# A change to a kernel

A Trainium2 kernel in Tile. Each change is traced through the code before it is run; then its result is given, and at the end why.

## The inputs

From the reference program:

~~~python
D_MODEL = 2048
BATCH = 1
SEQ = 256
DEPTH = 1
MIX_WIDTH = D_MODEL
HEAD_DIM = 128
ATTN_WIDTH = MIX_WIDTH // 2
ATTN_HEADS = ATTN_WIDTH // HEAD_DIM
POOL_WIDTH = MIX_WIDTH - ATTN_WIDTH
POOL_WINDOWS = (2, 4, 8, 16)
POOL_GROUPS = len(POOL_WINDOWS)
POOL_GROUP_WIDTH = POOL_WIDTH // POOL_GROUPS
IN_WIDTH = 3 * ATTN_WIDTH + POOL_WIDTH
MOBA_BLOCK = 256
MOBA_TOPK = 3
Q_CHUNK = 64
REL_BUCKETS = 32
REL_MAX_DIST = 1024
D_FF = 256 * ((8 * D_MODEL // 3 + 255) // 256)
CONV_WIDTH = 3
EPS = 1e-6
NEG = -1e30
kernel_name = 'hybrid_moba_pool_convffn'
_drawn_inputs = setup_inputs
def setup_inputs(seed: int = 0) -> dict:
    key = jax.random.key(seed)
    ks = jax.random.split(key, 16)
    f32 = jnp.float32
    nrm = lambda k, shape, s: jax.random.normal(k, shape, f32) * s
    return {
        'x': nrm(ks[0], (BATCH, SEQ, D_MODEL), 1.0),
        'attn_norm_g': 1.0 + nrm(ks[1], (DEPTH, D_MODEL), 0.02),
        'w_in': nrm(ks[2], (DEPTH, D_MODEL, IN_WIDTH), D_MODEL ** -0.5),
        'q_norm_g': 1.0 + nrm(ks[3], (DEPTH, HEAD_DIM), 0.02),
        'k_norm_g': 1.0 + nrm(ks[4], (DEPTH, HEAD_DIM), 0.02),
        'rel_bias': nrm(ks[5], (ATTN_HEADS, REL_BUCKETS), 0.5),
        'pool_w': nrm(ks[6], (DEPTH, POOL_GROUPS, POOL_GROUP_WIDTH, POOL_GROUP_WIDTH), POOL_GROUP_WIDTH ** -0.5),
        'pool_scale': 1.0 + nrm(ks[7], (DEPTH, POOL_WIDTH), 0.1),
        'w_out': nrm(ks[8], (DEPTH, MIX_WIDTH, D_MODEL), MIX_WIDTH ** -0.5),
        'ffn_norm_g': 1.0 + nrm(ks[9], (DEPTH, D_MODEL), 0.02),
        'w_up': nrm(ks[10], (DEPTH, D_MODEL, 2 * D_FF), D_MODEL ** -0.5),
        'conv_w': nrm(ks[11], (DEPTH, CONV_WIDTH, 2 * D_FF), CONV_WIDTH ** -0.5),
        'conv_b': nrm(ks[12], (DEPTH, 2 * D_FF), 0.01),
        'w_down': nrm(ks[13], (DEPTH, D_FF, D_MODEL), D_FF ** -0.5),
    }
def setup_inputs(seed=0):
    import zlib
    import numpy as np
    out = dict(_drawn_inputs(seed))
    spreads = {}
    factors = {'attn_norm_g': 4.403, 'q_norm_g': 8.0, 'k_norm_g': 8.0, 'ffn_norm_g': 4.177, 'conv_b': 8.0}
    for name, (base, spread) in spreads.items():
        noise = np.random.default_rng([zlib.crc32(name.encode()), seed]).standard_normal(out[name].shape)
        drawn = base * np.exp(spread * noise) if base else spread * noise
        out[name] = __import__('jax').numpy.asarray(drawn.astype(out[name].dtype))
    for name, factor in factors.items():
        out[name] = (out[name] * factor).astype(out[name].dtype)
    return out
~~~

## The kernel

This version passes the check below. Parts that the changes do not touch are left out, as marked.

~~~python
from contextlib import ExitStack
import numpy as np
import concourse.bass as bass
import concourse.tile as tile
from concourse import mybir
from concourse._compat import with_exitstack
F32 = mybir.dt.float32
F32R = mybir.dt.float32r
AF = mybir.ActivationFunctionType
OP = mybir.AluOpType
AX = mybir.AxisListType
P = 128
D = 2048
S = 256
NT = S // P
HD = 128
NH = 8
KT = D // P
DFF = 5632
NF = DFF // P
WINDOWS = (2, 4, 8, 16)
EPS = 1e-6
NEG = -1e30
L = 384
CH = 2048
HALF = CH // 2
AHEAD = 5
FROM = 36
AFTER_DOWN = (97, 145)
RAWS = 4
C_FFN, C_PS, C_QG, C_KG, C_CW, C_CB = 0, 16, 24, 25, 26, 26 + 3 * 2 * NF
NPAR = C_CB + 2 * NF
OK = (0, 4, 12, 8)
WOFF = ((32, 32), (16, 36))
THIRDS = ((0, 8), (8, 16), (16, 22))
SEVEN = 2 * (((1, 2, 3, 4, 5, 6), (1, 2, 3, 4, 5, 6, 7)),) + (((0, 1, 2, 3, 4), (0, 1, 2, 3)),)
EARLY = (37, 38, 40, 42, 44)
PLACES = ((2, 2.5, 3, 3.5, 4, 4.5, 5, 6, 6.5), (0, 0.5, 1, 1.5, 2, 2.5, 3, 4, 4.5, 5, 6, 6.5), (0, 0.5, 1, 1.5, 2, 2.5, 3, 3.5, 4))
def out_order(blocks, pools):
    a, b, *rest = blocks
    return [a[0], a[1], pools[0], b[0], pools[1], b[1], *a[2:], *b[2:]] + [h for c in rest for h in c]
def down_order(size, sevens, nb):
    return [*sevens, *(j for j in range(size) if j not in sevens)] if nb else list(range(size))
def plan():
    rows = [(k, i) for i, k in enumerate(24 * ["tok"] + 25 * ["feat"])]
    makes, t = list(EARLY), 0
    for (g0, g1), sevens, places in zip(THIRDS, SEVEN, PLACES):
        c = rows[-1][1] + 1
        makes += [len(rows) + 4 * int(p) + (5 if p % 1 else 2) for p in places]
        rows += [("feat", c + i) for i in range(4 * (g1 - g0))]
        c = rows[-1][1] + 1
        for nb in range(2):
            for i, j in enumerate(down_order(g1 - g0, sevens[nb], nb)):
                seven = j in sevens[nb]
                if seven:
                    rows.append(("sum", t))
                    t += 1
                rows.append(("rest" if seven else "tok", c + nb * (g1 - g0) + i))
    assert len(makes) == t, (len(makes), t)
    return rows, makes
def bucket(n):
    if n < 16:
        return n
    k = 0
    while n ** 16 >= 16 ** 16 * 64 ** (k + 1):
        k += 1
    return min(16 + k, 31)
@with_exitstack
def layer(ctx: ExitStack, tc: tile.TileContext, xT, wts, mix, par, rel_d, ident_d, icnt_d, out):
    nc = tc.nc
    ctx.enter_context(tc.manual_schedule())
    keep = ctx.enter_context(tc.tile_pool(name="keep", bufs=1))
    wpool = ctx.enter_context(tc.tile_pool(name="wpool", bufs=3))
    mm = ctx.enter_context(tc.tile_pool(name="mm", bufs=2, space=bass.MemoryType.PSUM))
    sm = ctx.enter_context(tc.tile_pool(name="sm", bufs=2, space=bass.MemoryType.PSUM))
    dram = ctx.enter_context(tc.tile_pool(name="dram", bufs=1, space=bass.MemoryType.DRAM))
    ectx = ExitStack()
    early = ectx.enter_context(tc.tile_pool(name="early", bufs=1))
    def acc(name):
        return mm.tile([P, 2, 512], F32, name=name, tag="acc")
    def aux(name):
        return mm.tile([P, 512], F32, name=name, tag="aux", bufs=2)
    def small(name):
        return sm.tile([P, 512], F32, name=name, tag="small")
    pv = keep.tile([P, NPAR], F32, name="pv")
    def col(c):
        return pv[:, c:c + 1]
    raws, wparts = {}, {}
    rows, makes = plan()
    mixed = [dram.tile([P, CH], F32, name=f"mixed{i}", tag=f"mixed{i}") for i in range(len(makes))]
    order = [r for c in range(len(rows)) for r in [c] + [("make", i) for i, m in enumerate(makes) if m == c]][4:]
    def width(c):
        return 1536 if rows[c][0] == "rest" else CH
    late, free, place = {}, [f"raw{i}" for i in range(RAWS)], {}
    def raw_tile(c):
        tag = place[c] = free.pop(0)
        pool = wpool if tag != f"raw{RAWS}" else late["pool"]
        return pool.tile([P, CH], F32, name="raw", tag=tag, bufs=1)
    def load(c, lo=0, n=None, queue=None):
        if c not in raws:
            raws[c] = raw_tile(c)
        if isinstance(c, tuple):
            src, n = mix[c[1]], CH
        else:
            kind, i = rows[c]
            src, n = (mixed if kind == "sum" else wts)[i], n or width(c)
        s = slice(lo, lo + n)
        (queue or nc.sync).dma_start(raws[c][:, s], src[:, s])
    def split_piece(c, lo, n):
        if c not in wparts:
            wparts[c] = high_tile(c), low_tile(c)
        wh, wl = (w[:, lo:lo + n] for w in wparts[c])
        w = raws[c][:, lo:lo + n]
        nc.scalar.activation(wh, w, AF.Copy)
        nc.vector.tensor_tensor(wl, w, wh.bitcast(F32), op=OP.subtract)
    def high_tile(c):
        o = WOFF[rows[c][0] == "feat"][0]
        return wpool.tile([P, CH + 64], F32R, name="wh", tag="wh", bufs=4)[:, o:o + CH]
    def low_tile(c):
        o = WOFF[rows[c][0] == "feat"][1]
        return wpool.tile([P, CH + 64], F32R, name="wl", tag="wl")[:, o:o + CH]
    def split_half(u):
        split_piece(u // 2, (u % 2) * HALF, HALF)
        if u % 2:
            release(u // 2)
    def split(c):
        split_piece(c, 0, CH)
        release(c)
    def high(c):
        wparts[c] = w, = (high_tile(c)[:, :width(c)],)
        nc.scalar.activation(w, raws[c][:, :width(c)], AF.Copy)
    def low(c):
        wh, = wparts[c]
        wl = low_tile(c)[:, :width(c)]
        nc.vector.tensor_tensor(wl, raws[c][:, :width(c)], wh.bitcast(F32), op=OP.subtract)
        wparts[c] = wh, wl
        release(c)
    def make(i):
        r = raws.pop(("make", i))
        t3, t2, t4 = (r[:, k * 512:(k + 1) * 512] for k in (0, 2, 3))
        nc.vector.tensor_tensor(r[:, :1024], r[:, :1024], r[:, 512:1536], op=OP.add)
        nc.vector.tensor_tensor(t2, t3, t2, op=OP.add)
        nc.vector.tensor_tensor(t4, t2, t4, op=OP.add)
        nc.sync.dma_start(mixed[i], r)
        later(2, lambda: refill(("make", i)))
    def half(u):
        c, k = where[u]
        parts = wparts.pop(c) if k else wparts[c]
        return tuple(w[:, k * HALF:(k + 1) * HALF] for w in parts)
    def release(c):
        raws.pop(c)
        refill(c)
    def refill(c):
        free.append(place.pop(c))
        load_next()
    def load_next():
        if order:
            c = order.pop(0)
            if not isinstance(c, tuple) and c < KT // 2:
                load_xT(2 * c, 2 * c + 2)
            load(c)
    def val_half(u, ps):
        ks = (u,) if u < KT - 2 else (KT - 2, KT - 1)
        parts = [half(k) for k in ks] if u < KT - 1 else st.pop("val")
        if u == KT - 2:
            st["val"] = parts
        if u == 0:
            (wh, wl), = parts
            for lo, n in FIRST:
                b, ws = lo // 512, slice(lo, lo + n)
                for a, w in ((0, wh), (1, wh), (0, wl)):
                    for t in range(NT):
                        nc.tensor.matmul(ps[b][:, t, lo % 512:lo % 512 + n], xh[:, 0, a, t * P:(t + 1) * P], w[:, ws],
                                         start=(a == 0 and w is wh and lo % 512 == 0), stop=False,
                                         skip_group_check=True)
            return
        for b in (0, 1) if u < KT - 2 else (u - KT + 2,):
            for k, (wh, wl) in zip(ks, parts):
                for t in range(NT):
                    ws, ts = slice(b * 512, (b + 1) * 512), slice(t * P, (t + 1) * P)
                    for n, (a, w) in enumerate(((0, wh), (0, wl), (1, wh))):
                        nc.tensor.matmul(ps[b][:, t, :], xh[:, k, a, ts], w[:, ws], start=False,
                                         stop=(k == KT - 1 and n == 2), skip_group_check=True)
    def tok_half(u, act, k0, ps, first, last):
        wh, wl = half(u)
        for k in range(2):
            for t in range(NT):
                ws, ts = slice(k * 512, (k + 1) * 512), slice(t * P, (t + 1) * P)
                for n, (a, w) in enumerate(((0, wh), (0, wl), (1, wh))):
                    nc.tensor.matmul(ps[:, t, :], act[:, k0 + k, a, ts], w[:, ws],
                                     start=(first and k == 0 and n == 0),
                                     stop=(last and k == 1 and n == 2))
    def feat_mm(ps, wh, wl, act, ks, first, last):
# ... lines 194 to 203 left out
    def feat_sum(ps, wh, wl, act, ks, first, last):
        for n, (ws, k) in enumerate(ks):
            for i, (w, a) in enumerate(((wh, 0), (wh, 1), (wl, 0))):
                nc.tensor.matmul(ps, w[:, ws], act[:, k, a, :], start=(first and n == 0 and i == 0),
                                 stop=(last and n == len(ks) - 1 and i == 2))
    def feat_half(u, act, k0, ps, first, last, mm=feat_mm):
        wh, wl = half(u)
        for m in range(2):
            mm(ps[m], wh, wl, act,
               [(slice(k * 256 + m * P, k * 256 + (m + 1) * P), k0 + k) for k in range(4)],
               "apart" if first and m == 0 and rows[where[u][0]][1] in AFTER_DOWN else first, last)
    xh = keep.tile([P, KT, 2, S], F32R, name="xh", tag="h")
    xboth = keep.tile([P, KT + 2 * KT * S], F32, name="xboth", tag="c")
    xin = xboth[:, KT:KT + KT * S].rearrange("p (k t) -> p k t", t=S)
    xsq = xboth[:, KT + KT * S:].rearrange("p (a n) -> p a n", a=4)
    ident = keep.tile([P, P], F32, name="ident")
    ones = keep.tile([P, P], F32, name="ones")
    def load_xT(k0, k1, queue=None):
        c = slice(KT + k0 * S if k0 else 0, KT + k1 * S)
        (queue or nc.sync).dma_start(xboth[:, c], xT[:, c])
    def x_split(k0, k1):
        for k in range(k0, k1):
            g = xboth[:, k:k + 1]
            nc.scalar.activation(xh[:, k, 0, :], xin[:, k, :], AF.Copy, scale=g)
            nc.vector.scalar_tensor_tensor(xh[:, k, 1, :], xin[:, k, :], g,
                                           xh[:, k, 0, :].bitcast(F32), op0=OP.mult, op1=OP.subtract)
    nc.vector.memset(ones, 1.0)
    PAD = 16
    rel = early.tile([NH, 32], F32, name="rel")
    rsb = early.tile([NH, L], F32, name="rsb", tag="e", bufs=3)
    icnt = early.tile([P, 4, 16], F32, name="icnt")
    v = early.tile([P, NT, NH * HD], F32, name="v")
    pa = [early.tile([P, 2, PAD + S], F32, name=f"pa{i}") for i in range(3)]
# ... lines 237 to 239 left out
    ps = small("ps_start")
    for _ in range(8):
        nc.tensor.matmul(ps[:, :P], ones, ones, start=True, stop=True)
    def x_first():
        hi, lo = xh[:, 0, 0, :], xh[:, 0, 1, :]
        nc.vector.tensor_scalar(hi, xin[:, 0, :], xboth[:, :1], None, op0=OP.mult)
        nc.vector.scalar_tensor_tensor(lo, xin[:, 0, :], xboth[:, :1], hi.bitcast(F32), op0=OP.mult, op1=OP.subtract)
    FIRST = ((0, 256), (256, 256), (512, 512))
# ... lines 248 to 275 left out
    band = dram.tile([NH, 32, L], F32, name="band")
    def load_consts():
        nc.sync.dma_start(pv, par)
        nc.sync.dma_start(rel, rel_d)
        nc.sync.dma_start(ident, ident_d)
    def load_late():
        nc.sync.dma_start(icnt, icnt_d)
    def bias_rows():
        nc.gpsimd.tensor_copy(rsb[:, S - 16:S], rel[:, 16:])
        ns = [bucket(n) for n in range(S)]
        for b in range(16, ns[-1] + 1):
            n0 = ns.index(b)
            n1 = n0 + ns.count(b)
            nc.gpsimd.tensor_copy(rsb[:, S - n1:S - n0], rel[:, 31 - b:32 - b].to_broadcast([NH, n1 - n0]))
        nc.gpsimd.dma_start(band, rsb[:, None, :].to_broadcast([NH, 32, L]))
    def bias_tile(h0, queue):
        t = early.tile([P, 4, S], F32, name="T", tag="T")
        for q in range(0, P, 32):
            src = bass.AP(tensor=band.tensor, offset=band.offset + h0 * 32 * L + P - 1 - q,
                          ap=[[L - 1, 32], [32 * L, 4], [1, S]])
            queue.dma_start(t[q:q + 32], src)
        return t
    def rsqrt(dst, t, n, pool, tag):
        s, r = tag if isinstance(tag, tuple) else (pool.tile([P, n], F32, name="rs" + i, tag=tag + i)
                                                   for i in ("_s", "_r"))
        nc.scalar.activation(s, t, AF.Ln)
        nc.scalar.activation(r, s, AF.Exp, scale=-0.5)
        nc.vector.tensor_tensor(s, r, r, op=OP.mult)
        nc.vector.scalar_tensor_tensor(s, s, -0.5, t, op0=OP.mult, op1=OP.mult)
        nc.vector.scalar_tensor_tensor(dst, s, 1.5, r, op0=OP.add, op1=OP.mult)
    def mean_sq(dst, ps):
        nc.vector.tensor_scalar(dst, ps, 1.0 / D, EPS, op0=OP.mult, op1=OP.add)
    def row_scale(dst, sq, pool):
        ps = small("ps_row")
        nc.tensor.matmul(ps[:, :S], ones, sq, start=True, stop=True)
        t = pool.tile([P, S], F32, name="trow", tag="trow")
        mean_sq(t, ps[:, :S])
        rsqrt(dst, t, S, pool, "w")
        return t
    st = {}
    qs = keep.tile([P, 1], F32, name="qs")
    e1 = keep.tile([P, NT], F32, name="e1")
    rrow = keep.tile([P, S], F32, name="rrow", tag="rrow")
    def square(a):
        nc.scalar.activation(xsq[:, a, :], xin[:, 4 * a:4 * a + 4, :], AF.Square)
    def add_squares(a, b, n):
        nc.vector.tensor_tensor(xsq[:, a, :n], xsq[:, a, :n], b, op=OP.add)
    def stats1():
        sq = xsq[:, 0, :S]
        t1 = early.tile([P, NT], F32, name="t1")
        trow = row_scale(rrow, sq, early)
        for t in range(NT):
            nc.vector.tensor_tensor_reduce(sq[:, t * P:(t + 1) * P], trow[:, t * P:(t + 1) * P], ident, 1.0, 0.0,
                                           op0=OP.mult, op1=OP.add, accum_out=t1[:, t:t + 1])
        nc.vector.tensor_scalar(e1, t1, EPS, None, op0=OP.mult)
        nc.vector.scalar_tensor_tensor(qs, col(C_QG), HD ** -0.5, col(C_KG), op0=OP.mult, op1=OP.mult)
    def v_evac(ps, b):
        nc.scalar.activation(v[:, :, b * 512:(b + 1) * 512], ps, AF.Copy)
    def raw_heads(ps, name):
        n = early.tile([P, NT * 4, HD], F32, name=name + "n", tag="hn", bufs=3)
        nc.scalar.activation(n, ps.rearrange("p t (h d) -> p (t h) d", d=HD), AF.Copy)
        return n
    def head_norm(n, name):
        sq = early.tile([P, NT * 4, HD], F32, name="sq", tag="sq")
        nc.scalar.activation(sq, n, AF.Square)
        m = early.tile([P, NT * 4], F32, name="m", tag="m")
# ... lines 342 to 345 left out
        r = early.tile([P, NT * 4], F32, name="hr", tag="hr")
# ... lines 347 to 349 left out
    def turn(src, name, n):
        x = early.tile([P, 4, n, 32], F32, name=name + "x", tag="hn" if n == 8 else "ex", bufs=3 if n == 8 else 2)
        nc.vector.transpose(x.rearrange("p j n b -> p n j b"), src.rearrange("p (n j b) -> p n j b", j=4, b=32))
        return x, dram.tile([P, 4 * n * 32], F32, name=name + "d", tag=name + "d")
    def store(xd, queue):
        x, d = xd
        queue.dma_start(d, x.rearrange("p j n b -> p (j n b)"))
    def land(dst, xd, n, queue):
        d = xd[1]
        for j in range(4):
            src = bass.AP(tensor=d.tensor, offset=d.offset + j * n * 32,
                          ap=[[4 * n * 32, 32], [32 * 4 * n * 32, 4], [1, n * 32]])
            queue.dma_start(dst[32 * j:32 * j + 32].rearrange("a i n b -> a i (n b)"), src)
    def head_T(d, name, tag):
        dst = early.tile([P, 4, NT * 4, 32], F32, name=name, tag=tag, bufs=3 if tag == "hn" else 1)
        land(dst, d, NT * 4, nc.gpsimd if tag == "hn" else nc.sync)
        return dst
    def gains(b):
        q = early.tile([P, NT * 4, 4, 32], F32, name="qT", tag="qT")
        nc.scalar.activation(q, st["qT", b].rearrange("p i n b -> p n i b"), AF.Copy, scale=qs)
        st["qT", b] = q.rearrange("p n i b -> p n (i b)")
    hst = {}
    HALVES = ((0, slice(0, P)), (1, slice(P, L)))
    def scores(h, qT, kT, T):
        j = h % 4
        ps = small("ps_s")
# ... lines 376 to 378 left out
        e = early.tile([P, L], F32, name="e", tag="e", bufs=3)
        mx = early.tile([P, 4], F32, name="mx", tag="mx", bufs=3)
# ... lines 381 to 385 left out
        def exps():
            for t, s in HALVES:
                nc.scalar.activation(e[:, s], e[:, s], AF.Exp, bias=mx[:, t:t + 1], accum_out=mx[:, 2 + t:3 + t])
        deferred.append(exps)
    def normalise(h):
        e, mx = hst[h]
        nc.vector.reciprocal(mx[:, 2:4], mx[:, 2:4])
        for t, s in HALVES:
            nc.vector.scalar_tensor_tensor(e[:, s], e[:, s], mx[:, 2 + t:3 + t], rrow[:, :(t + 1) * P],
                                           op0=OP.mult, op1=OP.mult)
    def probs_turn(h):
        hst[h] = turn(hst[h][0], f"e{h}", 3)
    def probs_T(h):
        d = hst[h]
        eT = early.tile([P, 4, 3, 32], F32, name="eT", tag="eT", bufs=3)
        land(eT, d, 3, nc.gpsimd)
        hst[h] = eT
    def head_out(h):
        eT = hst.pop(h)
        ps = aux("ps_av")
# ... lines 406 to 409 left out
        if "cat" not in st:
            st["cat"] = keep.tile([P, KT, 2, S], F32R, name="cat", tag="c")
# ... lines 412 to 414 left out
    def add_halves(dst, ps):
        nc.scalar.activation(dst, ps[:, :, S:], AF.Copy)
        while pending:
            pending.pop(0)()
        nc.vector.tensor_tensor(dst, ps[:, :, :S], dst, op=OP.add)
    def pool_window(ps, g):
        s = early.tile([P, 2, S], F32, name="pst", tag=("sq", "hn")[g % 2], bufs=(1, 3)[g % 2])
        add_halves(s, ps)
        nc.vector.tensor_tensor(pa[0][:, :, PAD:], s, rrow[:, None, :].to_broadcast([P, 2, S]), op=OP.mult)
        st["win", g] = s
    def window_sums(g, d, n):
        for _ in range(n):
            if d == WINDOWS[g]:
                return
            i = d.bit_length()
            cur, nxt = pa[0 if d == 1 else 1 + i % 2], pa[1 + (i + 1) % 2]
            nc.vector.tensor_tensor(nxt[:, :, PAD:], cur[:, :, PAD:], cur[:, :, PAD - d:PAD + S - d], op=OP.add)
            d *= 2
    def window_mean(g):
        s = st["win", g]
        cur = pa[1 + WINDOWS[g].bit_length() % 2]
        w = WINDOWS[g]
        nc.vector.tensor_tensor(cur[:, :, PAD:PAD + w], cur[:, :, PAD:PAD + w],
                                icnt[:, g:g + 1, :w].to_broadcast([P, 2, w]), op=OP.mult)
        nc.vector.scalar_tensor_tensor(s, cur[:, :, PAD:], 1.0 / w, pa[0][:, :, PAD:], op0=OP.mult, op1=OP.subtract)
    def pool_mixed(g):
        s = st.pop(("win", g))
        c = slice(8 + 2 * g, 10 + 2 * g)
        nc.scalar.activation(st["cat"][:, c, 0, :], s, AF.Copy)
        nc.vector.tensor_tensor(st["cat"][:, c, 1, :], s, st["cat"][:, c, 0, :].bitcast(F32), op=OP.subtract)
    def pool_half(u, g0):
        wh, wl = half(u)
        cat = st["cat"]
        for i in range(2):
            g = g0 - i
            ps = [(small if i else aux)("ps_pool")[:, :S] for m in range(2)]
            for m in range(2):
                feat_sum(ps[m], wh, wl, cat,
                         [(slice((2 * i + k) * 256 + m * P, (2 * i + k) * 256 + (m + 1) * P), 8 + 2 * g + k)
                          for k in range(2)], True, True)
            st["pool", i] = ps
        for i in range(2):
            g, ps = g0 - i, st.pop(("pool", i))
            parts = [(8 + 2 * g + m, ps[m], col(C_PS + 2 * g + m)) for m in range(2)]
            for k, src, gc in parts:
                nc.scalar.activation(cat[:, k, 0, :], src, AF.Copy, scale=gc)
            for k, src, gc in parts:
                nc.vector.scalar_tensor_tensor(cat[:, k, 1, :], src, gc, cat[:, k, 0, :].bitcast(F32),
                                               op0=OP.mult, op1=OP.subtract)
    steps, hooks, pre, deferred = [], [], {}, []
    hold, splits, now, agenda, firsts, pending = set(), [], [0], {}, {}, []
    where = []
    def later(n, f):
        agenda.setdefault(now[0] + n, []).append(f)
    def tok_block(post):
        box = {}
        for i in range(8):
            def run(u, i=i):
                if i == 0:
                    box["ps"] = acc("ps_tok")
                tok_half(u, xh, 2 * i, box["ps"], i == 0, i == 7)
                if i == 7:
                    post(box["ps"])
            steps.append([run])
    def feat_block(act, ks, post, final=False):
        box, runs = {}, []
        for i, k0 in enumerate(ks):
            def run(u, i=i, k0=k0):
                if i == 0:
                    box["acc"] = None if final else acc("ps_feat")
                    box["ps"] = [small("ps_feat")[:, :S] if final else box["acc"][:, m, :] for m in range(2)]
                feat_half(u, act(), k0, box["ps"], i == 0, i == len(ks) - 1, feat_sum if final else feat_mm)
                if i == len(ks) - 1:
                    post(box["ps"] if final else box["acc"])
            runs.append([run])
        return runs
    def after(u, f):
        hooks.append((u, f))
    XK = (0, 4, 8, 12)
    box_v = []
    for k in range(KT):
        def run(u):
            if u == 0:
                box_v.extend(acc("ps_val") for _ in range(2))
            val_half(u, box_v)
            if u >= KT - 2:
                nm = "kq"[u - KT + 2]
                st[nm, 0] = raw_heads(box_v[u - KT + 2], nm + "0")
        steps.append([run])
    for nm in "kq":
        tok_block(lambda ps, nm=nm: st.__setitem__((nm, 1), raw_heads(ps, nm + "1")))
    for b in range(2):
        tok_block(lambda ps, b=b: v_evac(ps, b))
    for g in (3, 2, 1, 0):
# ... lines 509 to 514 left out
        else:
            after(e, lambda g=g: (window_sums(g, 1, 1), window_mean(g)))
            after(e + 1, lambda g=g: deferred.append(lambda: pool_mixed(g)))
    for u in range(AHEAD, 8):
        pre[u - AHEAD] = lambda u=u: x_split(u, u + 1)
# ... lines 520 to 530 left out
    after(17, bias_rows)
    after(23, lambda: st.__setitem__(("T", 0), bias_tile(0, nc.gpsimd)))
    for b in range(2):
        for nm, u0, u1 in (("k", (19, 26)[b], (23, 41)[b]), ("q", (22, 36)[b], (26, 39)[b])):
            after(u0, lambda nm=nm, b=b: (st.__setitem__((nm, b), head_norm(st[nm, b], f"{nm}{b}")),
                                          store(st[nm, b], nc.gpsimd)))
            after(u1, lambda nm=nm, b=b: st.__setitem__(
                (nm + "T", b), head_T(st[nm, b], nm + "T", "kT" if nm == "k" else "hn")))
        after((31, 47)[b], lambda b=b: gains(b))
        for j in range(4):
# ... lines 541 to 543 left out
            after(u, lambda h=h, b=b: scores(h, st["qT", b], st["kT", b], st["T", b]))
            after(u + 1, lambda h=h: (normalise(h), probs_turn(h), store(hst[h], nc.gpsimd)))
            after(ul, lambda h=h: probs_T(h))
        if b == 0:
            after(41, lambda: st.__setitem__(("T", 1), bias_tile(4, nc.sync)))
    def open_late():
        ectx.close()
        pool = ctx.enter_context(tc.tile_pool(name="late", bufs=1))
        late["pool"] = pool
        late["prow"] = pool.tile([P, 8], F32, name="prow", tag="prow")
        late["qrow"] = pool.tile([32, 3, 8], F32, name="qrow", tag="qrow")
        late["x2f"] = [block("x2f").rearrange("p (k t) -> p k t", t=S) for _ in range(4)]
        for k0, k1 in ((0, 2), (2, 4), (4, 8), (8, 12), (12, KT)):
            nc.sync.dma_start(x2_tiles(k0, k1), xT[:, KT + k0 * S:KT + k1 * S].rearrange("p (k t) -> p k t", t=S))
        late["sq"] = pool.tile([P, 2, S], F32, name="sq2", tag="y1")
        late["u"] = pool.tile([P, 2, 2 + S], F32, name="u")
        nc.gpsimd.memset(late["u"][:, :, :2], 0.0)
        free.append(f"raw{RAWS}")
        load_next()
    def x2_tiles(k0, k1):
        return late["x2f"][k0 // 4][:, k0 % 4:k0 % 4 + k1 - k0, :]
    def scratch(name):
        return late["pool"].tile([P, 2, S], F32, name=name, tag="fs", bufs=2)
    def block(name, dt=F32):
        return late["pool"].tile([P, 1024], dt, name=name, tag="sums", bufs=6)
    def residual(ps, g):
        x2, s = x2_tiles(2 * g, 2 * g + 2), scratch("fs")
        add_halves(s, ps)
        nc.vector.tensor_tensor(x2, s, x2, op=OP.add)
        if g == 0:
            nc.scalar.activation(late["sq"], x2, AF.Square)
            return
        s = late["pool"].tile([P, 2, S], F32, name="xs", tag="y0")
        nc.scalar.activation(s, x2, AF.Square)
        nc.vector.tensor_tensor(late["sq"], late["sq"], s, op=OP.add)
    def x2_split(g):
        if "h" not in late:
            late["h"] = keep.tile([P, KT, 2, S], F32R, name="x2h", tag="h")
        x2, dst = x2_tiles(2 * g, 2 * g + 2), late["h"]
        for i in range(2):
            nc.scalar.activation(dst[:, 2 * g + i, 0, :], x2[:, i, :], AF.Copy, scale=col(C_FFN + 2 * g + i))
        for i in range(2):
            nc.vector.scalar_tensor_tensor(dst[:, 2 * g + i, 1, :], x2[:, i, :], col(C_FFN + 2 * g + i),
                                           dst[:, 2 * g + i, 0, :].bitcast(F32), op0=OP.mult, op1=OP.subtract)
    def x2_turn(q):
        if q == 0:
            late["x2"] = late["pool"].tile([P, NT, D], F32, name="x2")
        x = block("x2x").rearrange("p (n j b) -> p n j b", n=8, j=4)
        nc.vector.transpose(x.rearrange("p n j b -> p j n b"),
                            x2_tiles(4 * q, 4 * q + 4).rearrange("p j (n b) -> p j n b", b=32))
        d = dram.tile([P, 1024], F32, name="x2d", tag="x2d", bufs=2)
        nc.gpsimd.dma_start(d, x.rearrange("p n j b -> p (n j b)"))
        for i in range(4):
            for t in range(NT):
                dst = late["x2"][32 * i:32 * i + 32, t, q * 512:(q + 1) * 512]
                nc.gpsimd.dma_start(dst.rearrange("c (j f) -> c j f", j=4),
                                    bass.AP(tensor=d.tensor, offset=d.offset + t * 512 + i * 128,
                                            ap=[[1024, 32], [32 * 1024, 4], [1, 128]]))
    def sums2():
        sq, pool = late["sq"], late["pool"]
        x, r, q = sq[:, 1, :], late["prow"], late["qrow"]
        nc.vector.transpose(x, sq[:, 0, :])
# ... lines 606 to 611 left out
        d = dram.tile([32, 8], F32, name="row_d", tag="row_d")
        nc.gpsimd.dma_start(d, q[:, 0, :])
        late["row"] = pool.tile([P, 2, S], F32, name="row", tag="y0")[:, 0, :]
        nc.gpsimd.dma_start(late["row"], bass.AP(tensor=d.tensor, offset=d.offset, ap=[[0, P], [1, S]]))
    def stats2():
        late["rrow"] = keep.tile([P, S], F32, name="rrow2", tag="rrow")
        a, b = scratch("rs0"), scratch("rs1")
        t = a[:, 0, :]
        mean_sq(t.rearrange("p (j a) -> p a j", a=32), late["row"].rearrange("p (a j) -> p a j", j=8))
        rsqrt(late["rrow"], t, S, late["pool"], (a[:, 1, :], b[:, 0, :]))
    o0 = len(steps)
    outs = []
    for g in range(D // 256):
        def post(ps, g=g):
            residual(ps, g)
            if g == D // 256 - 1:
                sq = late["sq"]
                nc.vector.tensor_tensor(sq[:, 0, :], sq[:, 0, :], sq[:, 1, :], op=OP.add)
                sums2()
                x2_split(g)
        outs.append(feat_block(lambda: st["cat"], OK, post))
    pools = [[lambda u, g=g: pool_half(u, g)] for g in (3, 1)]
    steps += out_order(outs, pools)
# ... lines 635 to 637 left out
    def conv_in(ps):
        s = scratch("fs")
        add_halves(s, ps)
        nc.vector.tensor_tensor(late["u"][:, :, 2:], s, late["rrow"][:, None, :].to_broadcast([P, 2, S]), op=OP.mult)
    def conv(f0_, which, apart=None):
        u = late["u"]
        y = late["pool"].tile([P, 2, S], F32, name="y", tag=f"y{which}")
        z = [scratch("z") for _ in range(2)]
        def half_of(m):
            f = f0_ + m
            cw = [col(C_CW + i * 2 * NF + f) for i in range(3)]
            nc.scalar.activation(y[:, m, :], u[:, m, 2:], AF.Identity, scale=cw[2], bias=col(C_CB + f))
            for i in range(2):
                nc.scalar.activation(z[i][:, m, :], u[:, m, 1 - i:1 - i + S], AF.Copy, scale=cw[1 - i])
        half_of(0)
        later(apart, lambda: half_of(1)) if apart else half_of(1)
        return y, z
    def taps(y, z):
        for t in z:
            nc.vector.tensor_tensor(y, y, t, op=OP.add)
        return y
    def gate(ps, g):
        if g == 0:
            stats2()
        conv_in(ps)
        def rest(parts):
            y = late["gate"] = taps(*parts)
            pending.append(lambda: nc.scalar.activation(y, y, AF.Silu))
        def start():
            parts = conv(2 * g, 0)
            later(2, lambda: rest(parts))
        deferred.append(start)
    def value(ps, g, j, seven, end, at_once):
        conv_in(ps)
        def join(y):
            if j == 0:
                late["hid"] = keep.tile([P, KT, 2, S], F32R, name="hid", tag="c")
            hid, ks = late["hid"], slice(2 * j, 2 * j + 2)
            nc.vector.tensor_tensor(y, y, late["gate"], op=OP.mult)
            pending.append(lambda: nc.scalar.activation(hid[:, ks, 0, :], y, AF.Copy))
            if end:
                pending.pop()()
            later(1 if end and at_once else 2, lambda: rest2(y, hid, ks))
        def rest(parts):
            y = taps(*parts)
            if end:
                later(1 if at_once else 2, lambda: join(y))
            else:
                join(y)
        def start():
            if end and at_once:
                later(2, apart)
                return
            parts = conv(NF + 2 * g, 1)
            later(4 if end else 2, lambda: rest(parts))
        def apart():
            parts = conv(NF + 2 * g, 1, 2)
            later(4, lambda: rest(parts))
        deferred.append(start)
        def rest2(y, hid, ks):
            nc.vector.tensor_tensor(hid[:, ks, 1, :], y, hid[:, ks, 0, :].bitcast(F32), op=OP.subtract)
            if seven:
                f = lambda: late.__setitem__(("S", j), left_sums(y, end, at_once))
                later(16, f) if end else f()
    def left_sums(y, alone, at_once):
        s = y.rearrange("p a (b n) -> p (a b) n", n=P)
        parts = block("sums", F32R).rearrange("p (a b n) -> p a b n", a=2, n=P)
        for out_, a, b, op in ((3, 3, 1, OP.subtract), (1, 0, 1, OP.subtract), (0, 3, 0, OP.add), (2, 2, 0, OP.subtract)):
            nc.vector.tensor_tensor(s[:, out_, :], s[:, a, :], s[:, b, :], op=op)
        pending.append(lambda: nc.scalar.activation(parts[:, 0], s, AF.Copy))
        low_part = lambda: nc.vector.tensor_tensor(parts[:, 1], s, parts[:, 0].bitcast(F32), op=OP.subtract)
        if alone:
            pending.pop()()
            later(2, low_part)
        elif at_once:
            later(5, low_part)
        else:
            firsts.setdefault(now[0] + 4, []).append(low_part)
        return parts
    def product(ps, left, right, first, last):
        (ah, al), (wh, wl) = left, right
        for n, (a, w) in enumerate(((ah, wh), (ah, wl), (al, wh))):
            nc.tensor.matmul(ps, a, w, start=(first and n == 0), stop=(last and n == 2), skip_group_check=True)
    def quarters(c):
        return [tuple(w[:, i * 512:(i + 1) * 512] for w in wparts[c]) for i in range(wparts[c][0].shape[1] // 512)]
    def seven_mixed(u, j, run, first):
        c = where[u][0]
        t3, t1, t2, t4 = quarters(c)
        del wparts[c]
        s2, s3, _, s1 = (tuple(late["S", j][:, a, i, :] for a in range(2)) for i in range(4))
        a22 = tuple(late["hid"][:, 2 * j + 1, a, P:] for a in range(2))
        p1, p5, p6, p7 = run["p"]
        product(p6, s2, t2, first, False)
        product(p7, s3, t3, first, False)
        product(run["c"][1][0], a22, t4, (1, 0) in run["left"], False)
        product(p5, s1, t1, first, False)
    def seven_rest(u, j, run, first, last):
        c = where[u][0]
        b11, b22, b21 = quarters(c)
        del wparts[c]
        a11, a12 = (tuple(late["hid"][:, 2 * j + k, a, :P] for a in range(2)) for k in range(2))
        s4 = tuple(late["S", j][:, a, 2, :] for a in range(2))
        c0 = run["c"][0]
        product(run["p"][0], a11, b11, first, last)
        product(c0[0], a12, b21, (0, 0) in run["left"], False)
        product(c0[1], s4, b22, (0, 1) in run["left"], False)
        run["left"] &= {(1, 1)}
        if last:
            a = scratch("sa").rearrange("p a n -> p (a n)")
            nc.scalar.activation(a, run["p"][0], AF.Copy)
            deferred.append(lambda: seven_sums(run, a))
    def seven_sums(run, a):
        x2, c = late["x2"], run["x2"]
        _, p5, p6, p7 = run.pop("p")
        adds = [lambda: nc.vector.tensor_tensor(c(0, 0), a, c(0, 0), op=OP.add),
                lambda: nc.vector.tensor_tensor(c(0, 1), c(0, 1), b, op=OP.subtract),
                lambda: nc.vector.tensor_tensor(c(1, 0), d, c(1, 0), op=OP.add),
                lambda: nc.vector.tensor_tensor(c(1, 1), c(1, 1), d, op=OP.subtract)]
        if run["n"]:
            b = scratch("sb")
        else:
            b = late["pool"].tile([P, 2, S], F32, name="sb", tag="y0")
        b = b.rearrange("p a n -> p (a n)")
        nc.vector.tensor_tensor(b, a, p6, op=OP.subtract)
        if run["n"]:
            adds.pop(0)()
        d = scratch("sd").rearrange("p a n -> p (a n)")
        nc.vector.tensor_tensor(d, b, p7, op=OP.add)
        second = x2[:, :, run["n"] + 512:run["n"] + 1024]
        nc.vector.tensor_tensor(second, second, p5[:, None, :].to_broadcast([P, 2, 512]), op=OP.subtract)
        for i, f in enumerate(adds):
            f() if run["end"] else later((2 if run["n"] else 4) + 2 * min(i, 2), f)
    def eight_products(u, j, run, fresh, last, final):
        hid = late["hid"]
        parts = [half(u), half(u + 1)]
        for t in range(NT):
            for b in range(2):
                cuts, c = [(run["c"][t][b], 0, 512, (t, b) in fresh)], run["c"][t][b]
                if final and t and b:
                    cuts = [(c[:, :256], 0, 256, (t, b) in fresh), (run["spare"][:, :256], 256, 256, True)]
                for ps, lo, m, new in cuts:
                    w = slice(b * 512 + lo, b * 512 + lo + m)
                    for i, (wh, wl) in enumerate(parts):
                        act = tuple(hid[:, 2 * j + i, a, t * P:(t + 1) * P] for a in range(2))
                        product(ps, act, (wh[:, w], wl[:, w]), new and i == 0, last and i == 1)
                    if final and t and not lo:
                        run["done"](t, b * 512, 512)
                    if lo:
                        x2 = late["x2"][:, t, run["n"] + 768:run["n"] + 1024]
                        nc.vector.tensor_tensor(x2, ps, x2, op=OP.add)
                        nc.sync.dma_start(out[:, t, run["n"] + 768:run["n"] + 1024], x2)
            if last and not (final and t):
                run["done"](t, 0, 1024)
            while splits:
                splits.pop()()
    for n, ((g0, g1), sevens) in enumerate(zip(THIRDS, SEVEN)):
        ups = []
        for g in range(g0, g1):
            ups.append(feat_block(lambda: late["h"], XK, lambda ps, g=g: gate(ps, g)))
            ups.append(feat_block(lambda: late["h"], XK,
                                  lambda ps, g=g, j=g - g0, sevens=sevens, end=g == g1 - 1: value(ps, g, j, any(j in s for s in sevens), end, sevens[0][0] == 0 and g >= g1 - 2)))
        u0 = len(steps)
        steps += [h for b in ups for h in b]
        if n == 0:
            for q in range(4):
                after(u0 + 2 + 3 * q, lambda q=q: x2_turn(q))
        for nb in range(2):
            run = {"n": nb * 1024, "end": n == 2 and nb == 1}
            def done(t, lo, m, run=run, n=n, nb=nb):
                x2 = late["x2"][:, t, run["n"] + lo:run["n"] + lo + m]
                c = run["c"][t]
                if m == 1024:
                    parts = [(c[b], x2[:, b * 512:(b + 1) * 512]) for b in range(2)]
                else:
                    parts = [(c[lo // 512], x2)]
                for b, (ps, x) in enumerate(parts):
                    add = lambda ps=ps, x=x: nc.vector.tensor_tensor(x, ps, x, op=OP.add)
                    later(3, add) if not nb and t and b else add()
                if n == 2:
                    k = min(m, 768 - lo) if nb and t else m
                    store = lambda: nc.sync.dma_start(out[:, t, run["n"] + lo:run["n"] + lo + k], x2[:, :k])
                    store() if nb else later(9, store)
            run["done"] = done
            run["x2"] = lambda t, b, run=run: late["x2"][:, t, run["n"] + b * 512:run["n"] + (b + 1) * 512]
            fresh0 = {(t, b) for t in range(NT) for b in range(2)}
            js = down_order(g1 - g0, sevens[nb], nb)
            for j in js:
                def chunk(u, j=j, nb=nb, run=run, sevens=sevens[nb], js=js, fresh0=fresh0, end=n == 2 and nb == 1):
                    if j == js[0]:
                        run["left"] = set(fresh0)
                        pair = [acc("ps_down") for _ in range(2)]
                        ones_ = [[f("ps_down") for f in (aux, small)] for _ in range(2)]
                        twos = [[t[:, b, :] for b in range(2)] for t in pair]
                        if nb:
                            (p6, p7), (p5, p1), (c10, c00), (c01, c11) = twos + ones_
                            run["c"] = [[c00, c01], [c10, c11]]
                        else:
                            run["c"], ((p6, p7), (p5, p1)) = ones_, twos
                        run["p"] = p1, p5, p6, p7
                        run["spare"] = twos[0][0]
                    if j in sevens:
                        seven_mixed(u, j, run, j == sevens[0])
                    else:
                        eight_products(u, j, run, run["left"], j == js[-1], end and j == js[-1])
                        run["left"] = set()
                if j == js[-1]:
                    hold.add(len(steps))
                steps.append([chunk])
                steps.append([lambda u, j=j, run=run, sevens=sevens[nb]: j in sevens and
                              seven_rest(u, j, run, j == sevens[0], j == sevens[-1])])
    for u, f in hooks:
        steps[u].append(f)
    n = len(steps)
    assert n == 2 * wts.shape[0], (n, wts.shape)
    starts = {}
    for c, (kind, i) in enumerate(rows):
        for k in range(1 if kind in ("sum", "rest") else 2):
            where.append((c, k))
        starts[len(where) - k - 1] = c
    assert n == len(where), (n, len(where))
    for u in range(n):
        if u in pre:
            pre[u]()
        if u + AHEAD < 8:
            split_half(u + AHEAD)
        elif u in starts:
            c, now[0] = starts[u] + 2, u
            for f in firsts.pop(u, ()):
# ... lines 866 to 870 left out
            if FROM <= c < len(rows):
                splits.append(lambda c=c: low(c))
                if u not in hold:
                    splits.pop()()
            for i, m in enumerate(makes):
                if m == c:
                    make(i)
# ... lines 878 to 884 left out
def turned(a):
    return a.reshape(-1, 4, 4, 4, 32).transpose(0, 1, 3, 2, 4).reshape(-1, D)
def chunks(w_in, pool_w, w_out, w_up, w_down):
    def tok(w, c0):
        return [w[k:k + 256, c0:c0 + 512].reshape(2, P, 512).transpose(1, 0, 2).reshape(P, HALF)
                for k in range(0, D, 256)]
    mix = []
    def pair(w, k, c0, seven):
        b11, b12, b21, b22 = (w[(k + i) * P:(k + i + 1) * P, c0 + j * 512:c0 + (j + 1) * 512]
                              for i in range(2) for j in range(2))
        if seven:
            mix.append(np.concatenate([b22, b12, b11, b21], axis=1))
            return [np.concatenate([b11, b22], axis=1), np.concatenate([b21, np.zeros_like(b21)], axis=1)]
        return [np.concatenate([b11, b12], axis=1), np.concatenate([b21, b22], axis=1)]
    def feat(w, c0, ks):
        return [w[k * P:(k + 4) * P, c0:c0 + 256].reshape(4, P, 256).transpose(1, 0, 2).reshape(P, HALF) for k in ks]
    XK = (0, 4, 8, 12)
    out = [np.concatenate([w_in[k:k + P, 1024:1536], w_in[k:k + P, :512]], axis=1) for k in range(0, D, P)]
    for c0 in (1536, 512, 2048, 2560):
        out += tok(w_in, c0)
    pw = feat(pool_w[::-1].reshape(4 * 256, 256), 0, (0, 4))
    for g in (3, 2, 1, 0):
        out += feat(w_in, 3072 + 256 * g, XK)
    out += out_order([feat(w_out, 256 * g, OK) for g in range(D // 256)], pw)
    w_down = turned(w_down)
    for (g0, g1), sevens in zip(THIRDS, SEVEN):
        for g in range(g0, g1):
            out += feat(w_up, 256 * g, XK) + feat(w_up, DFF + 256 * g, XK)
        for nb in range(2):
            for j in down_order(g1 - g0, sevens[nb], nb):
                out += pair(w_down, 2 * (g0 + j), 1024 * nb, j in sevens[nb])
    return np.stack([np.concatenate(out[i:i + 2], axis=1) for i in range(0, len(out), 2)]), np.stack(mix)
def kernel(x, attn_norm_g, w_in, q_norm_g, k_norm_g, rel_bias, pool_w, pool_scale,
           w_out, ffn_norm_g, w_up, conv_w, conv_b, w_down):
    import concourse.bacc as bacc
    from concourse.bass_utils import run_bass_kernel_spmd
    x, w_in, pool_w, w_out, w_up, w_down = (np.asarray(a)[0] for a in (x, w_in, pool_w, w_out, w_up, w_down))
    def cols(a):
        a = np.asarray(a)[0]
        return a.reshape(-1, P).T
    par = np.concatenate([cols(ffn_norm_g), cols(pool_scale), cols(q_norm_g),
                          cols(k_norm_g), cols(conv_w), cols(conv_b)], axis=1)
    icnt = np.ones((P, 4, 16), np.float32)
    for g, w in enumerate(WINDOWS):
        icnt[:, g, :w] = np.float32(w) / (np.arange(w) + 1).astype(np.float32)
    wts, mix = chunks(w_in, pool_w, w_out, w_up, w_down)
    arrays = {
        "xT": np.concatenate([cols(attn_norm_g), x.T.reshape(KT, P, S).transpose(1, 0, 2).reshape(P, KT * S)], axis=1),
        "wts": wts,
        "mix": mix,
        "par": par,
        "rel": np.asarray(rel_bias)[:, ::-1],
        "ident": np.eye(P, dtype=np.float32),
        "icnt": icnt,
    }
    arrays = {f"in_{k}": np.ascontiguousarray(a) for k, a in arrays.items()}
    nc = bacc.Bacc("TRN2", target_bir_lowering=False, num_devices=1, dynamic_dma_scratch_size=8192)
    args = [nc.dram_tensor(k, a.shape, mybir.dt.from_np(a.dtype), kind="ExternalInput").ap()
            for k, a in arrays.items()]
    out = nc.dram_tensor("out", (P, NT, D), F32, kind="ExternalOutput").ap()
    with tile.TileContext(nc) as tc:
        layer(tc, *args, out)
    r = run_bass_kernel_spmd(nc, [arrays], core_ids=[0])
    return np.ascontiguousarray(turned(r.results[0]["out"].transpose(1, 0, 2))).reshape(1, S, D)
~~~

## The check

Each version is built for the chip and then run in the instruction-level simulator with its race detector on. The run must end, and the outputs must be finite and agree with the reference within bounds. A version can fail by a data race, a semaphore race, a deadlock, NaN or inf, wrong values, a read of memory that it has not written, or a refusal by the build. The simulator fills memory that was never written with NaN and refuses most reads of bytes that still belong to an earlier tile. Tile gives a tile its slot at its first write; tiles of one tag take their slots in the order in which the code first writes them, while other ready work may be reordered; a deadlock over slots is found when the kernel is built. The race detector takes semaphore waits and drains, with what follows from them, as order. Queue order serves between TensorE's matmuls and transposes, except in the row-tile case below; on another engine it does not order a compute instruction's write after an earlier compute instruction's read, whatever the distance. It also counts as data races, when nothing orders them, two engines on one PSUM bank and 32-partition quadrant, reads included; two matmuls from different row tiles of one tiling mode into one bank and quadrant; and two Pool instructions in which different Q7 cores both read or both write the same 16 partitions, the cores being counted from each operand's start partition. A wait on an engine's compute instruction covers its earlier compute instructions. Most reads of SBUF or PSUM bytes last written under another tensor's name are refused, padding included.

## Change 1, to the kernel above

~~~diff
--- before.py
+++ after.py
@@ -33,14 +33,14 @@
 OK = (0, 4, 12, 8)
 WOFF = ((32, 32), (16, 36))
 THIRDS = ((0, 8), (8, 16), (16, 22))
-SEVEN = 2 * (((1, 2, 3, 4, 5, 6), (1, 2, 3, 4, 5, 6, 7)),) + (((0, 1, 2, 3, 4), (0, 1, 2, 3)),)
-EARLY = (37, 38, 40, 42, 44)
+SEVEN = 2 * (2 * ((1, 2, 3, 4, 5, 6, 7),),) + (((0, 1, 2, 3, 4), (0, 1, 2, 3)),)
+EARLY = (16, 27, 37, 38, 40, 42, 44)
 PLACES = ((2, 2.5, 3, 3.5, 4, 4.5, 5, 6, 6.5), (0, 0.5, 1, 1.5, 2, 2.5, 3, 4, 4.5, 5, 6, 6.5), (0, 0.5, 1, 1.5, 2, 2.5, 3, 3.5, 4))
 def out_order(blocks, pools):
     a, b, *rest = blocks
     return [a[0], a[1], pools[0], b[0], pools[1], b[1], *a[2:], *b[2:]] + [h for c in rest for h in c]
-def down_order(size, sevens, nb):
-    return [*sevens, *(j for j in range(size) if j not in sevens)] if nb else list(range(size))
+def down_order(size, sevens):
+    return [*sevens, *(j for j in range(size) if j not in sevens)]
 def plan():
     rows = [(k, i) for i, k in enumerate(24 * ["tok"] + 25 * ["feat"])]
     makes, t = list(EARLY), 0
@@ -50,7 +50,7 @@
         rows += [("feat", c + i) for i in range(4 * (g1 - g0))]
         c = rows[-1][1] + 1
         for nb in range(2):
-            for i, j in enumerate(down_order(g1 - g0, sevens[nb], nb)):
+            for i, j in enumerate(down_order(g1 - g0, sevens[nb])):
                 seven = j in sevens[nb]
                 if seven:
                     rows.append(("sum", t))
@@ -556,10 +556,12 @@
         for k0, k1 in ((0, 2), (2, 4), (4, 8), (8, 12), (12, KT)):
             nc.sync.dma_start(x2_tiles(k0, k1), xT[:, KT + k0 * S:KT + k1 * S].rearrange("p (k t) -> p k t", t=S))
         late["sq"] = pool.tile([P, 2, S], F32, name="sq2", tag="y1")
-        late["u"] = pool.tile([P, 2, 2 + S], F32, name="u")
-        nc.gpsimd.memset(late["u"][:, :, :2], 0.0)
+        new_u()
         free.append(f"raw{RAWS}")
         load_next()
+    def new_u():
+        late["u"] = late["pool"].tile([P, 2, 2 + S], F32, name="u", tag="u")
+        nc.gpsimd.memset(late["u"][:, :, :2], 0.0)
     def x2_tiles(k0, k1):
         return late["x2f"][k0 // 4][:, k0 % 4:k0 % 4 + k1 - k0, :]
     def scratch(name):
@@ -659,6 +661,8 @@
     def gate(ps, g):
         if g == 0:
             stats2()
+        elif any(g == g0 for g0, _ in THIRDS):
+            new_u()
         conv_in(ps)
         def rest(parts):
             y = late["gate"] = taps(*parts)
@@ -698,14 +702,19 @@
             nc.vector.tensor_tensor(hid[:, ks, 1, :], y, hid[:, ks, 0, :].bitcast(F32), op=OP.subtract)
             if seven:
                 f = lambda: late.__setitem__(("S", j), left_sums(y, end, at_once))
-                later(16, f) if end else f()
+                later(1, f) if end else f()
     def left_sums(y, alone, at_once):
         s = y.rearrange("p a (b n) -> p (a b) n", n=P)
-        parts = block("sums", F32R).rearrange("p (a b n) -> p a b n", a=2, n=P)
+        if alone:
+            pair = [late["pool"].tile([P, n], F32R, name="sums7", tag=tag)[:, :512] for n, tag in ((516, "u"), (512, "y0"))]
+        else:
+            parts = block("sums", F32R)
+            pair = [parts[:, :512], parts[:, 512:]]
+        pair = [t.rearrange("p (b n) -> p b n", n=P) for t in pair]
         for out_, a, b, op in ((3, 3, 1, OP.subtract), (1, 0, 1, OP.subtract), (0, 3, 0, OP.add), (2, 2, 0, OP.subtract)):
             nc.vector.tensor_tensor(s[:, out_, :], s[:, a, :], s[:, b, :], op=op)
-        pending.append(lambda: nc.scalar.activation(parts[:, 0], s, AF.Copy))
-        low_part = lambda: nc.vector.tensor_tensor(parts[:, 1], s, parts[:, 0].bitcast(F32), op=OP.subtract)
+        pending.append(lambda: nc.scalar.activation(pair[0], s, AF.Copy))
+        low_part = lambda: nc.vector.tensor_tensor(pair[1], s, pair[0].bitcast(F32), op=OP.subtract)
         if alone:
             pending.pop()()
             later(2, low_part)
@@ -713,7 +722,7 @@
             later(5, low_part)
         else:
             firsts.setdefault(now[0] + 4, []).append(low_part)
-        return parts
+        return pair
     def product(ps, left, right, first, last):
         (ah, al), (wh, wl) = left, right
         for n, (a, w) in enumerate(((ah, wh), (ah, wl), (al, wh))):
@@ -724,7 +733,7 @@
         c = where[u][0]
         t3, t1, t2, t4 = quarters(c)
         del wparts[c]
-        s2, s3, _, s1 = (tuple(late["S", j][:, a, i, :] for a in range(2)) for i in range(4))
+        s2, s3, _, s1 = (tuple(t[:, i, :] for t in late["S", j]) for i in range(4))
         a22 = tuple(late["hid"][:, 2 * j + 1, a, P:] for a in range(2))
         p1, p5, p6, p7 = run["p"]
         product(p6, s2, t2, first, False)
@@ -736,7 +745,7 @@
         b11, b22, b21 = quarters(c)
         del wparts[c]
         a11, a12 = (tuple(late["hid"][:, 2 * j + k, a, :P] for a in range(2)) for k in range(2))
-        s4 = tuple(late["S", j][:, a, 2, :] for a in range(2))
+        s4 = tuple(t[:, 2, :] for t in late["S", j])
         c0 = run["c"][0]
         product(run["p"][0], a11, b11, first, last)
         product(c0[0], a12, b21, (0, 0) in run["left"], False)
@@ -756,7 +765,7 @@
         if run["n"]:
             b = scratch("sb")
         else:
-            b = late["pool"].tile([P, 2, S], F32, name="sb", tag="y0")
+            b = late["pool"].tile([P, 2, S], F32, name="sb", tag="y1")
         b = b.rearrange("p a n -> p (a n)")
         nc.vector.tensor_tensor(b, a, p6, op=OP.subtract)
         if run["n"]:
@@ -795,7 +804,7 @@
         for g in range(g0, g1):
             ups.append(feat_block(lambda: late["h"], XK, lambda ps, g=g: gate(ps, g)))
             ups.append(feat_block(lambda: late["h"], XK,
-                                  lambda ps, g=g, j=g - g0, sevens=sevens, end=g == g1 - 1: value(ps, g, j, any(j in s for s in sevens), end, sevens[0][0] == 0 and g >= g1 - 2)))
+                                  lambda ps, g=g, j=g - g0, sevens=sevens, end=g == g1 - 1: value(ps, g, j, any(j in s for s in sevens), end, g >= g1 - 2)))
         u0 = len(steps)
         steps += [h for b in ups for h in b]
         if n == 0:
@@ -820,7 +829,7 @@
             run["done"] = done
             run["x2"] = lambda t, b, run=run: late["x2"][:, t, run["n"] + b * 512:run["n"] + (b + 1) * 512]
             fresh0 = {(t, b) for t in range(NT) for b in range(2)}
-            js = down_order(g1 - g0, sevens[nb], nb)
+            js = down_order(g1 - g0, sevens[nb])
             for j in js:
                 def chunk(u, j=j, nb=nb, run=run, sevens=sevens[nb], js=js, fresh0=fresh0, end=n == 2 and nb == 1):
                     if j == js[0]:
@@ -911,7 +920,7 @@
         for g in range(g0, g1):
             out += feat(w_up, 256 * g, XK) + feat(w_up, DFF + 256 * g, XK)
         for nb in range(2):
-            for j in down_order(g1 - g0, sevens[nb], nb):
+            for j in down_order(g1 - g0, sevens[nb]):
                 out += pair(w_down, 2 * (g0 + j), 1024 * nb, j in sevens[nb])
     return np.stack([np.concatenate(out[i:i + 2], axis=1) for i in range(0, len(out), 2)]), np.stack(mix)
 def kernel(x, attn_norm_g, w_in, q_norm_g, k_norm_g, rel_bias, pool_w, pool_scale,
~~~

### Trace

1. The hunks in order.
   - `SEVEN`, `EARLY`: j=7 also becomes a seven in half nb=0 of the first two thirds, and two more makes appear, at 16 and 27.
   - `down_order`: loses `nb`, so sevens always go first. This affects `plan`, `js` and the host's `chunks`.
   - `open_late`, `new_u`: "u" is now given as an explicit `tag=`, memset again at g=8 and g=16.
   - `value`: j=7's `left_sums` runs at later(1) instead of 16, and `at_once` holds in every third for g >= g1-2.
   - `left_sums`: the `alone` case takes tags "u" (516) and "y0" (512) and returns a pair, which the readers index.
   - `seven_sums`: "sb" for nb=0 moves from tag "y0" to "y1".

2. Does `assert len(makes) == t` hold? The sevens are 7+7, 7+7 and 5+4, so t=37. The makes are 7 + 9+12+9 = 37. Before, both were 35. It holds.

3. Is every mixed[i] written before its sum row is loaded?
   - Rows 0..48, then feat 49..80, then down rows from 81.
   - One half of 7 sevens and one tok is 15 rows, so down covers 81..110. It needs sums 0..13.
   - Makes 7..15 fall at 59, 62, 63, 66, 67, 70, 71, 75, 78, so index 13 is at 71.
   - The second third starts at 111. Makes 16..27 fall at 113..140, its feat rows end at 142, and it needs 14..27.
   - The last third starts at 173. Makes 28..36 end at 191, with down rows from 197.
   - All are made before the loads, which run four or five rows ahead.

4. Do weight indices shift? "sum" rows take no wts index. The first down group uses 81..96, so the next feat is 97, matching `AFTER_DOWN`. The device and `chunks` use the same `down_order`, and `mix` is appended in the order in which t grows. The step count stays two per j. No mismatch.

5. Is the raw present at make(0), c=16? `order` puts ("make",0) directly after row 16. With four slots, the outstanding set before row 16 is released is 16, make0, 17, 18. `raws.pop(("make", i))` therefore finds it, and `refill` comes at later(2). Row 27 works alike. The split lines for c < FROM are left out, but row 16 precedes the make in the order whatever they do. `load_next` touches xT only for c < 8.

6. Accumulation flags with j=1 first in nb=0.
   - `run["left"]` starts with all four. `seven_mixed` starts c10 and p6, p7, p5. `seven_rest` starts p1, c00 and c01, then leaves {(1,1)}.
   - For j=2..7 none of those starts again.
   - `eight_products` for j=0 has only (1,1) fresh, so c11 starts there.
   - Each of these tiles is its own 2 KiB bank, so a start clears no other group's written bits under the Trainium skill's PSUM page.
   - p1 closes at j == sevens[-1] = 7, and `seven_sums` follows.

7. Timing of j=7. Let U be the first down step; value 7 posts at U-1.
   - How `deferred` is drained is left out. With `start` run at now=U: `apart` U+2, second half U+4, `rest` U+6, `join` U+7, `rest2` U+8, `left_sums` U+9, `low_part` U+11.
   - In nb=0, j=1 has steps U and U+1, and j=7 has U+12 and U+13. So `late["S", 7]` exists and both its parts are written before U+12.
   - Steps U..U+14 are all starts, because sum and rest rows take one step each. No agenda key falls between starts. An earlier drain only moves the chain forward.

8. Does j=6 with `at_once` harm y1? Its value posts at U-9, `rest2` comes near U-6 or U-4, and `low_part` at +5, thus U-1 or U+1. The pending high copy is popped by an `add_halves` at U-5 or U-1, before it. The next "y1" tile is first written by `apart`, at U or U+2 respectively. Read before release in both cases. S6 is needed at U+10.

9. Tag "u" under sums7.
   - The last reads of the conv's u are `half_of(1)` at U+4, and sums7 is first written at U+9.
   - Its last reader is `seven_rest` of j=7 in nb=1: nb=1 starts at U+16, so steps U+28 and U+29.
   - The next write is the `new_u` memset in the next third's first gate post, at U+35.
   - `conv` keeps `u = late["u"]` locally, and no old closure survives that far. Program order and slot order agree, so no cycle appears.

10. Are stale bytes read in the new u? The memset covers columns 0..1 of both halves, `conv_in` writes `[:, :, 2:]`, and the reads span 0..257. Every read byte is written under the new tile. sums7 writes and reads 512 of its 516 columns, never the remainder. In the last third j=5 is not a seven, so no sums7 arises there.

11. Tag "y0". The gate tile of g=7 is last read by `join` at U+7, and pair[1] is first written at U+11. It must live to U+29. The old "sb" in y0 would have fallen at about U+14, between those; it now takes "y1". No other y0 tile is written before the next gate conv. Closed by `tag="y1"`.

12. Is y1 free for "sb"? In the first two thirds y7 is last read at U+11 and `seven_sums` is queued at U+13. In the last third y5 is last read by `rest2` at U+8, and the last `seven_rest` of nb=0 is at U+9. The delayed adds use b until about U+20, and the next value conv is beyond U+32. Free.

13. Shapes and operands. Each of the pair is [P,4,128], as is `s`. ScalarE Copy and VectorE subtract write F32R in SBUF, then TensorE reads it. `left_sums` alters `y` in place only after `rest2`'s reads. `pending.pop()()` takes the entry just appended. Tag u grows by 8 bytes, from 2056 to 2064.

14. "sums" slots: S1..S6 fill six buffers; S7 no longer needs one, so it cannot wait on S1. "fs" scratch: z0 and z1 are finished at U+6, and "sa" comes at U+13.

15. Numerics: one more block pair per half goes through the seven-product form, same algebra, with hi/lo parts as before. The growth in rounding is small.

16. Weighing: every traced place closes. The riskiest access is TensorE reading S7 from tags "u" and "y0" at U+12 and U+28; `later(1, f)` and the move of "sb" to "y1" close it. What remains open is the unseen draining of `deferred` and the agenda. The forecast is that the version passes.

Verdict before the run: it passes the check (chance of passing: 83 in 100).

### Result

The version passed the check. It also gave the right result on a Trainium2 chip.

## Why change 1 passed

A near version deadlocked:

~~~text
DeadlockException: Deadlock detected!
Tile sums_3697 (needed by I-3787, InstActivation from kernel.py::715) is waiting for a slot of tag 'sums' (without tag= or offset=, a tile's tag is its name) of pool 'late' (bufs=6); all of that tag's slots are held by sums_3073, sums_3074, sums_3281, sums_3282, sums_3489, sums_3490.
Tile raw_3796 (needed by I-3797, InstDMACopy from kernel.py::108) is waiting for a slot of tag 'raw4' of pool 'late' (bufs=1); all of that tag's slots are held by raw_3598.
If the tiles on a line above must be live at the same time, raise bufs= for their tag or give some of them another tag.
  line 953, in kernel: with tile.TileContext(nc) as tc:
~~~

From that version to this one:

~~~diff
--- before.py
+++ after.py
@@ -709,5 +709,6 @@
             pair = [late["pool"].tile([P, n], F32R, name="sums7", tag=tag)[:, :512] for n, tag in ((516, "u"), (512, "y0"))]
         else:
-            pair = list(block("sums", F32R).rearrange("p (a n) -> p a n", a=2)[:, a, :] for a in range(2))
+            parts = block("sums", F32R)
+            pair = [parts[:, :512], parts[:, 512:]]
         pair = [t.rearrange("p (b n) -> p b n", n=P) for t in pair]
         for out_, a, b, op in ((3, 3, 1, OP.subtract), (1, 0, 1, OP.subtract), (0, 3, 0, OP.add), (2, 2, 0, OP.subtract)):
@@ -765,5 +766,5 @@
             b = scratch("sb")
         else:
-            b = late["pool"].tile([P, 2, S], F32, name="sb", tag="y0")
+            b = late["pool"].tile([P, 2, S], F32, name="sb", tag="y1")
         b = b.rearrange("p a n -> p (a n)")
         nc.vector.tensor_tensor(b, a, p6, op=OP.subtract)
~~~

The tightest place is the tag "sums", with `bufs=6`. In the first two thirds j=1 to 6 each need one tile, and all six stay live until the down steps. `parts = block("sums", F32R)` takes one tile and slices it twice. j=7 takes "u" and "y0" instead.

The near version calls `block` inside a generator over `a`, so each j takes two tiles. The message fits: the held tiles come in consecutive pairs (3073/3074, 3281/3282, 3489/3490), 208 apart, and 3490 − 1 + 208 is 3697. j=1, 2 and 3 thus fill six slots, and the ScalarE copy I-3787 for j=4 waits. The holders' readers are the down matmuls, which come after the remaining up blocks. The `raw4` wait is likely a consequence. The deciding rule is in the message: all slots of a tag held by live tiles. The tile count comes from the code.

The other differing line puts nb=0's "sb" on "y1". On "y0" it would wait for the low half of S7, which nb=1 still reads, while nb=1 needs banks that `seven_sums` must release. That is likely a second deadlock. The message does not name it, and alone it is not run.

The trace in hindsight. The forecast was right. Step 14 (one "sums" slot per j, S7 elsewhere) and step 11 ("sb" off "y0") decided it, though step 14 did not name the single `block` call.

Step 13 is false: "from 2056 to 2064". The old u tile is `[P, 2, 2 + S]`, 516 elements or 2064 bytes, so the tag does not grow.

Step 15 is false: "one more block pair per half". Only nb=0 of the first two thirds gains j=7; nb=1 already had it.

Steps 7 to 9, 11, 12 and 14 rested on the left-out draining of `deferred` and the agenda, and step 5 on left-out split lines. The pass settles those doubts for this version, and the rounding doubt of step 15.

To carry over. When a change splits a pooled tile into parts, count how often the allocating call runs per iteration, a generator's body included, and compare the live tiles with `bufs`. When a long-lived tile borrows a tag, check every other tile of that tag first written before its last read.
